# A change to a kernel

A Trainium2 kernel in Tile for eight cores. Each change is traced through the code before it is run; then its result is given, and at the end why.

## The inputs

From the reference program:

~~~python
D_MODEL = 1024
BATCH = 1
SEQ = 256
DEPTH = 2
N_MIXERS = 2
N_HEADS = 16
HEAD_DIM = D_MODEL // N_HEADS
MOBA_BLOCK = 256
MOBA_TOPK = 3
Q_CHUNK = 64
CONV_WIDTH = 31
D_FF = 2816
N_SUB = 3
N_ATTN = (DEPTH + 1) // 2
N_CONV = DEPTH // 2
EPS = 1e-6
kernel_name = "moba_conformer_conv_hybrid_adaln"
_drawn_inputs = setup_float32
def setup_float32(seed: int = 0) -> dict:
    key = jax.random.key(0)
    ks = jax.random.split(key, 24)
    D = D_MODEL
    nrm = lambda k, shape, fan_in: jax.random.normal(k, shape, jnp.float32) * (fan_in ** -0.5)
    small = lambda k, shape, s: jax.random.normal(k, shape, jnp.float32) * s
    return {
        "x": jax.random.normal(ks[0], (BATCH, SEQ, D), jnp.float32),
        "c": jax.random.normal(ks[1], (BATCH, D), jnp.float32),
        "norm_g": 1.0 + small(ks[2], (DEPTH, N_SUB, D), 0.02),
        "ada_w": nrm(ks[3], (DEPTH, D, N_SUB * 3 * D), D),
        "ada_b": small(ks[4], (DEPTH, N_SUB * 3 * D), 0.02),
        "ffn_w_in": nrm(ks[5], (DEPTH, 2, D, 2 * D_FF), D),
        "ffn_w_out": nrm(ks[6], (DEPTH, 2, D_FF, D), D_FF),
        "attn_w_qkv": nrm(ks[7], (N_ATTN, D, 3 * N_HEADS * HEAD_DIM), D),
        "attn_g_q": 1.0 + small(ks[8], (N_ATTN, HEAD_DIM), 0.02),
        "attn_g_k": 1.0 + small(ks[9], (N_ATTN, HEAD_DIM), 0.02),
        "attn_w_o": nrm(ks[10], (N_ATTN, N_HEADS * HEAD_DIM, D), N_HEADS * HEAD_DIM),
        "conv_w_pw1": nrm(ks[11], (N_CONV, D, 2 * D), D),
        "conv_b_pw1": small(ks[12], (N_CONV, 2 * D), 0.02),
        "conv_w_dw": nrm(ks[13], (N_CONV, CONV_WIDTH, D), CONV_WIDTH),
        "conv_b_dw": small(ks[14], (N_CONV, D), 0.02),
        "conv_ln_g": 1.0 + small(ks[15], (N_CONV, D), 0.02),
        "conv_ln_b": small(ks[16], (N_CONV, D), 0.02),
        "conv_w_pw2": nrm(ks[17], (N_CONV, D, D), D),
        "conv_b_pw2": small(ks[18], (N_CONV, D), 0.02),
    }
def setup_float32(seed=0):
    import zlib
    import numpy as np
    out = dict(_drawn_inputs(seed))
    spreads = {}
    factors = {'norm_g': 3.196,
     'attn_g_q': 8.0,
     'attn_g_k': 8.0,
     'conv_b_pw1': 8.0,
     'conv_b_dw': 6.927,
     'conv_ln_g': 8.0,
     'conv_ln_b': 8.0,
     'conv_b_pw2': 5.934}
    for name, (base, spread) in spreads.items():
        noise = np.random.default_rng([zlib.crc32(name.encode()), seed]).standard_normal(out[name].shape)
        drawn = base * np.exp(spread * noise) if base else spread * noise
        out[name] = __import__('jax').numpy.asarray(drawn.astype(out[name].dtype))
    for name, factor in factors.items():
        out[name] = (out[name] * factor).astype(out[name].dtype)
    return out
def setup_inputs():
    return {k: jnp.asarray(v).astype(jnp.bfloat16) for k, v in setup_float32(0).items()}
~~~

## The kernel

This version passes the check below. Lines that stand in the diff are not repeated here, as marked.

~~~python
import numpy as np
import concourse.bass as bass
from concourse import mybir
BF = mybir.dt.bfloat16
HF = mybir.dt.float16
F32 = mybir.dt.float32
I32 = mybir.dt.int32
ALU = mybir.AluOpType
ACT = mybir.ActivationFunctionType
AX = mybir.AxisListType
# ... lines 11 to 17 stand in the diff
        "ada_w": (None, ALL, None),
        "ffn_w_out": (None, None, ALL, None),
        "attn_w_o": (None, ALL, None),
        "conv_w_pw2": (None, ALL, None),
# ... lines 22 to 27 stand in the diff
    d = (k - 128 - q).astype(np.float32)
    d[d > 0] = -1e30
    slopes = np.array([2.0 ** (-8.0 * (h + 1) / 16) for h in range(16)], np.float32)
    sl = np.repeat(slopes.reshape(8, 1, 2), 128, axis=1).reshape(1024, 2)
    return d, np.ascontiguousarray(sl)
def kernel(tc, ins, outs):
    nc = tc.nc
    V, S, P, T = nc.vector, nc.scalar, nc.gpsimd, nc.tensor
    out = outs[0]
    dist_np, slope_np = alibi_tables()
    dist_d = nc.inline_tensor(dist_np, name="alibi_dist")
    slope_d = nc.inline_tensor(slope_np, name="alibi_slope")
    from contextlib import ExitStack
    with ExitStack() as st:
        W = st.enter_context(tc.sbuf_pool(name="wts", bufs=1))
        X = st.enter_context(tc.sbuf_pool(name="xch", bufs=1))
        K = st.enter_context(tc.sbuf_pool(name="wrk", bufs=2))
        PS = st.enter_context(tc.psum_pool(name="ps", bufs=1))
        def ps_up():
            return PS.tile([128, 512], F32, tag="up", bufs=4, name="ps_up")
# ... lines 48 to 57 stand in the diff
            src = ins["ada_w"][j // 3, :, (j % 3) * 3072:(j % 3) * 3072 + 3072]
            for v in range(3):
                if j == 0:
                    nc.scalar.dma_start(out=t[:, 1024 * v:1024 * v + 1024], in_=src[:, 1024 * v:1024 * v + 1024])
# ... lines 62 to 87 stand in the diff
            d = nc.sync.dma_start(out=out_, in_=in_)
            if len(chain) >= DEPTH:
                tc.add_manual_dep(d.ins, chain[-DEPTH].ins.name,
                                  mybir.DependencyInfo(mybir.DependencyClass.Sync, mybir.DependencyReason.DATA), reason="pace")
            chain.append(d)
        def load_wi(n):
            l, w = n // 2, n % 2
            t = W.tile([128, 8, 2, 352], BF, tag="wi", bufs=3, name=f"wi{n}")
            for kt in range(8):
                src = ins["ffn_w_in"][l, w, kt * 128:(kt + 1) * 128, :].rearrange("p (two f) -> p two f", two=2)
                bulk(t[:, kt], src[:, :, bass.ds(pid * 352, 352)])
# ... lines 99 to 115 stand in the diff
                src = ins["attn_w_qkv"][0, k4 * 256:(k4 + 1) * 256, :].rearrange("(kt p) f -> p kt f", p=128)
                bulk(wqkv[:, 2 * k4:2 * k4 + 2, m, :], src[:, :, bass.ds(pid * 128 + m * 1024, 128)])
        dist = W.tile([128, 256], F32, name="dist")
        bulk(dist[:], dist_d[:])
        wao = W.tile([128, 1024], BF, name="wao")
        bulk(wao[:], ins["attn_w_o"][0])
        load_ada(2)
        load_wi(1)
        load_wo(1)
        load_ada(3)
        load_wi(2)
        load_wo(2)
        load_ada(4)
        wp1 = W.tile([128, 8, 2, 128], BF, name="wp1")
        for k2 in range(2):
            for m in range(2):
                src = ins["conv_w_pw1"][0, k2 * 512:(k2 + 1) * 512, :].rearrange("(kt p) f -> p kt f", p=128)
                bulk(wp1[:, 4 * k2:4 * k2 + 4, m, :], src[:, :, bass.ds(pid * 128 + m * 1024, 128)])
        wp2 = W.tile([128, 1024], BF, name="wp2")
        bulk(wp2[:], ins["conv_w_pw2"][0])
# ... lines 136 to 153 stand in the diff
        rx_c = [X.tile([128, 8, 16], HF, name=f"rx_c{h}") for h in range(2)]
        rx_z = [X.tile([128, 8, 16], HF, name=f"rx_z{h}") for h in range(2)]
        rx_o = [X.tile([128, 1024], BF, name=f"rx_o{h}") for h in range(2)]
# ... lines 157 to 162 stand in the diff
            cc.wait_inc(s, inc, acquire=[dst[:]])
        c_t = W.tile([128, 1], F32, name="c_t")
        S.activation(c_t[:], c_raw[:], ACT.Tanh, scale=0.5)
        c_s = W.tile([128, 1], F32, name="c_s")
        V.tensor_scalar(c_s[:], c_t[:], 0.5, 0.5, ALU.mult, ALU.add)
        c_f = W.tile([128, 1], F32, name="c_f")
        V.tensor_tensor(c_f[:], c_s[:], c_raw[:], ALU.mult)
        c2 = W.tile([128, 2], HF, name="c2")
        V.tensor_copy(c2[:, 0:1], c_f[:])
        V.tensor_tensor(c2[:, 1:2], c_f[:], c2[:, 0:1], ALU.subtract)
        gp, shift, gate = [None] * 6, [None] * 6, [None] * 6
        def mods_send(j):
            pm = ps_s()
            for i in range(24):
                T.matmul(pm[:, 2 * i:2 * i + 2], ada[j][:, 128 * i:128 * i + 128], c2[:], start=True, stop=True)
            ms = K.tile([128, 24], F32, name="msend")
            V.tensor_reduce(ms[:], pm[:, 0:48].rearrange("p (c two) -> p c two", two=2), AX.X, ALU.add)
# ... lines 180 to 193 stand in the diff
            V.tensor_reduce(m[:], rx_m[j][:].rearrange("p r c -> p c r"), AX.X, ALU.add)
            V.tensor_tensor(m[:], m[:], b, ALU.add)
# ... lines 196 to 207 stand in the diff
            return t.rearrange("p (k a) -> p k a", k=8)
        xT = [W.tile([128, 128], F32, name=f"xT{h}") for h in range(2)]
        def load_xT():
# ... lines 211 to 348 stand in the diff
                    T.matmul(po[64 * hh:64 * hh + 64, 0:128], vS[kb][:, 64 * hh:64 * hh + 64], pts[:, hh * nk + kb, :],
# ... lines 350 to 499 stand in the diff
~~~

## The check

Each version is built for the chip and then run in the instruction-level simulator with its race detector on. The run must end, and the outputs must be finite and agree with the reference within bounds. A version can fail by a data race, a semaphore race, a deadlock, NaN or inf, wrong values, a read of memory that it has not written, or a refusal by the build. The simulator fills memory that was never written with NaN and refuses most reads of bytes that still belong to an earlier tile. Tile gives a tile its slot at its first write; tiles of one tag take their slots in the order in which the code first writes them, while other ready work may be reordered; a deadlock over slots is found when the kernel is built.

## Change 1, to the kernel above

~~~diff
--- before.py
+++ after.py
@@ -11,7 +11,9 @@
 G = [list(range(8))]
 ALL = ("core_a", "core_b", "hbm")
 EPS = 1e-6
+RS_MAGIC, RS_M, RS_N, RS_C = float(0x5F3759DF), -3.334442, 4.997493, 0.37550926
 DEPTH = 3
+MOD_GAP = (0, 8.0, 8.0, 8.0, 8.0, 8.0)
 def input_shard_spec():
     return {
         "c": (None, ALL),
@@ -22,6 +24,21 @@
         "conv_w_dw": (None, None, ALL),
         "conv_b_dw": (None, ALL),
     }
+def merge(chains):
+    ready = [t for t, _ in chains]
+    gens = [g for _, g in chains]
+    live = set(range(len(gens)))
+    free = 0.0
+    while live:
+        i = min(live, key=lambda k: (ready[k], k))
+        t = max(ready[i], free)
+        try:
+            pe, lat = gens[i].send(None)
+        except StopIteration:
+            live.discard(i)
+            continue
+        free = t + pe
+        ready[i] = free + lat
 def alibi_tables():
     q = np.arange(128)[:, None]
     k = np.arange(256)[None, :]
@@ -48,10 +65,13 @@
         def ps_y():
             return PS.tile([128, 512], F32, tag="y", bufs=2, name="ps_y")
         def ps_s():
-            return PS.tile([128, 512], F32, tag="s", bufs=2, name="ps_s")
-        pid = nc.sync.partition_id()
+            return PS.tile([128, 256], F32, tag="s", bufs=2, name="ps_s")
         c_raw = W.tile([128, 1], BF, name="c_raw")
         nc.scalar.dma_start(out=c_raw[:], in_=ins["c"][0, :].rearrange("(p o) -> p o", o=1))
+        st1 = W.tile([128, 128], BF, name="st1")
+        st2 = W.tile([128, 128], BF, name="st2")
+        nc.sync.dma_start(out=st1[0:72, :], in_=ins["ada_b"][0, :].rearrange("(r p) -> r p", p=128))
+        nc.sync.dma_start(out=st1[72:120, :], in_=ins["norm_g"].rearrange("l s (r p) -> (l s r) p", p=128))
         ada = []
         def load_ada(j):
             t = W.tile([128, 3072], BF, tag="ada", bufs=3, name="ada")
@@ -62,26 +82,17 @@
                 else:
                     bulk(t[:, 1024 * v:1024 * v + 1024], src[:, 1024 * v:1024 * v + 1024])
             ada.append(t)
+        load_ada(0)
+        pid = nc.sync.partition_id()
         x_raw = W.tile([32, 1024], BF, name="x_raw")
         for h in range(2):
             nc.sync.dma_start(out=x_raw[16 * h:16 * h + 16, :], in_=ins["x"][0, bass.ds(pid * 16 + 128 * h, 16), :])
-        st1 = W.tile([128, 128], BF, name="st1")
-        st2 = W.tile([128, 128], BF, name="st2")
-        nc.gpsimd.dma_start(out=st1[0:72, :], in_=ins["ada_b"][0, :].rearrange("(r p) -> r p", p=128))
-        nc.gpsimd.dma_start(out=st1[72:120, :], in_=ins["norm_g"].rearrange("l s (r p) -> (l s r) p", p=128))
         for i, nm in enumerate(("attn_g_q", "attn_g_k")):
-            for hh in range(2):
-                nc.gpsimd.dma_start(out=st1[120 + i:121 + i, 64 * hh:64 * hh + 64], in_=ins[nm][:, :])
-        nc.gpsimd.dma_start(out=st1[122:123, :], in_=ins["conv_b_dw"][:, :])
-        nc.sync.dma_start(out=st1[123:124, :], in_=ins["conv_b_pw1"][:, bass.ds(pid * 128, 128)])
-        nc.sync.dma_start(out=st1[124:125, :], in_=ins["conv_b_pw1"][:, bass.ds(pid * 128 + 1024, 128)])
-        nc.gpsimd.dma_start(out=st2[0:72, :], in_=ins["ada_b"][1, :].rearrange("(r p) -> r p", p=128))
-        nc.gpsimd.dma_start(out=st2[72:80, :], in_=ins["conv_ln_g"].rearrange("o (r p) -> (o r) p", p=128))
-        nc.gpsimd.dma_start(out=st2[80:88, :], in_=ins["conv_ln_b"].rearrange("o (r p) -> (o r) p", p=128))
-        nc.gpsimd.dma_start(out=st2[88:96, :], in_=ins["conv_b_pw2"].rearrange("o (r p) -> (o r) p", p=128))
-        nc.gpsimd.dma_start(out=st2[96:127, :], in_=ins["conv_w_dw"][0])
-        slope = W.tile([128, 2], F32, name="slope")
-        nc.sync.dma_start(out=slope[:], in_=slope_d[bass.ds(pid * 128, 128), :])
+            nc.sync.dma_start(out=st1[120 + i:121 + i, :].rearrange("o (u d) -> o u d", u=2),
+                              in_=ins[nm][:, None, :].broadcast_to([1, 2, 64]))
+        nc.sync.dma_start(out=st1[122:123, :], in_=ins["conv_b_dw"][:, :])
+        nc.sync.dma_start(out=st1[123:125, :],
+                          in_=ins["conv_b_pw1"].rearrange("o (m f) -> (o m) f", m=2)[:, bass.ds(pid * 128, 128)])
         wi, wo = [], []
         chain = []
         def bulk(out_, in_):
@@ -99,17 +110,33 @@
             wi.append(t)
         def load_wo(n):
             l, w = n // 2, n % 2
-            t = W.tile([128, 3, 1024], BF, tag="wo", bufs=3, name=f"wo{n}")
-            P.memset(t[0:32, 2, :], 0.0)
+            t = W.tile([128, 3, 1024], BF, tag="wo", bufs=4, name=f"wo{n}")
+            V.memset(t[0:32, 2, :], 0.0)
             src = ins["ffn_w_out"][l, w]
             bulk(t[:, 0, :], src[0:128, :])
             bulk(t[:, 1, :], src[128:256, :])
             bulk(t[32:128, 2, :], src[256:352, :])
             wo.append(t)
-        load_ada(0)
+        ident = W.tile([128, 128], HF, name="ident")
+        V.memset(ident[:], 0.0)
+        P.affine_select(out=ident[:], in_=ident[:], compare_op=ALU.not_equal, fill=1.0, base=0,
+                        pattern=[[-1, 128]], channel_multiplier=1)
+        ones = W.tile([128, 128], HF, name="ones")
+        V.memset(ones[:], 1.0)
+        epsr = W.tile([1, 256], F32, name="epsr")
+        V.memset(epsr[:], EPS)
+        oner = W.tile([1, 128], F32, name="oner")
+        V.memset(oner[:], 1.0)
         load_wi(0)
+        load_ada(1)
         load_wo(0)
-        load_ada(1)
+        nc.sync.dma_start(out=st2[0:72, :], in_=ins["ada_b"][1, :].rearrange("(r p) -> r p", p=128))
+        nc.sync.dma_start(out=st2[72:80, :], in_=ins["conv_ln_g"].rearrange("o (r p) -> (o r) p", p=128))
+        nc.sync.dma_start(out=st2[80:88, :], in_=ins["conv_ln_b"].rearrange("o (r p) -> (o r) p", p=128))
+        nc.sync.dma_start(out=st2[88:96, :], in_=ins["conv_b_pw2"].rearrange("o (r p) -> (o r) p", p=128))
+        nc.sync.dma_start(out=st2[96:127, :], in_=ins["conv_w_dw"][0])
+        slope = W.tile([128, 2], F32, name="slope")
+        nc.sync.dma_start(out=slope[:], in_=slope_d[bass.ds(pid * 128, 128), :])
         wqkv = W.tile([128, 8, 3, 128], BF, name="wqkv")
         for k4 in range(4):
             for m in range(3):
@@ -136,18 +163,6 @@
         load_ada(5)
         load_wi(3)
         load_wo(3)
-        ident = W.tile([128, 128], HF, name="ident")
-        P.memset(ident[:], 0.0)
-        P.affine_select(out=ident[:], in_=ident[:], compare_op=ALU.not_equal, fill=1.0, base=0,
-                        pattern=[[-1, 128]], channel_multiplier=1)
-        ones = W.tile([128, 128], HF, name="ones")
-        V.memset(ones[:], 1.0)
-        hsel = W.tile([128, 2], HF, name="hsel")
-        V.memset(hsel[:], 0.0)
-        V.memset(hsel[0:64, 0:1], 1.0)
-        V.memset(hsel[64:128, 1:2], 1.0)
-        identf = W.tile([128, 128], F32, name="identf")
-        V.tensor_copy(identf[:], ident[:])
         rx_m = [X.tile([128, 8, 24], F32, name=f"rx_m{j}") for j in range(6)]
         rx_h = [[X.tile([128, 8, 128], HF, name=f"rx_h{j}{h}") for h in range(2)] for j in range(6)]
         rx_y = [[X.tile([128, 8, 128], HF, name=f"rx_y{j}{h}") for h in range(2)] for j in range(6)]
@@ -157,6 +172,8 @@
         shared = rx_m + sum(rx_h, []) + sum(rx_y, []) + rx_c + rx_z + rx_o
         cc = st.enter_context(tc.collective(replica_groups=G, shared_outs=[t[:] for t in shared], sems=len(shared)))
         sem_of = {id(t): s for t, s in zip(shared, cc.sems)}
+        EN = mybir.EngineType
+        st.enter_context(tc.manual_schedule(engines={EN.PE, EN.Activation, EN.DVE, EN.Pool}))
         def send(dst, src, **kw):
             s = sem_of[id(dst)]
             inc = cc.remote_dma_broadcast_einops(dst[:], src, remote_sem=s, **kw)
@@ -180,14 +197,35 @@
             send(rx_m[j], ms[:], repeat="R p f -> S p R f")
         pst1 = W.tile([128, 128], F32, name="pst1")
         pst2 = W.tile([128, 128], F32, name="pst2")
+        hblk = W.tile([128, 128], HF, name="hblk")
+        identf = W.tile([128, 128], F32, name="identf")
+        bg2 = W.tile([128, 1], F32, name="bg2")
+        gqk = W.tile([128, 2], F32, name="gqk")
+        bias = W.tile([128, 2, 256], F32, name="bias")
+        diag = W.tile([128, 31, 128], HF, name="diag")
+        ub = W.tile([128, 288], HF, name="ub")
+        gb = W.tile([128, 8], F32, name="gb")
         def params1():
             p = ps_s()
             T.matmul(p[:, 0:125], st1[0:125, :], ident[0:125, 0:125], start=True, stop=True)
             S.copy(pst1[:, 0:125], p[:, 0:125])
+            V.tensor_scalar(pst1[:, 72:120], pst1[:, 72:120], RS_C, None, ALU.mult)
         def params2():
             p = ps_s()
             T.matmul(p[:, 0:127], st2[0:127, :], ident[0:127, 0:127], start=True, stop=True)
             S.copy(pst2[:, 0:127], p[:, 0:127])
+            V.tensor_scalar(pst2[:, 72:80], pst2[:, 72:80], RS_C, None, ALU.mult)
+            V.tensor_scalar(pst2[:, 96:127], pst2[:, 96:127], 0.5, None, ALU.mult)
+        def attn_prep():
+            for hh in range(2):
+                V.tensor_scalar(bias[:, hh, :], dist[:], slope[:, hh:hh + 1], -1.0, ALU.mult, ALU.mult)
+            V.tensor_scalar(gqk[:, 0:1], pst1[:, 120:121], -0.125 * RS_C, None, ALU.mult)
+            V.tensor_scalar(gqk[:, 1:2], pst1[:, 121:122], RS_C, None, ALU.mult)
+        dn = [0]
+        def mk_diag(n):
+            for t in range(dn[0], min(31, dn[0] + n)):
+                P.tensor_scalar(diag[:, t, :], ident[:], pst2[:, 96 + t:97 + t], None, ALU.mult)
+            dn[0] += n
         def mods_fin(j):
             b = (pst1 if j < 3 else pst2)[:, 24 * (j % 3):24 * (j % 3) + 24]
             m = W.tile([128, 24], F32, name=f"mod{j}")
@@ -196,12 +234,14 @@
             g = W.tile([128, 8], F32, name=f"gp{j}")
             V.scalar_tensor_tensor(g[:], m[:, 8:16], 1.0, pst1[:, 72 + 8 * j:80 + 8 * j], ALU.add, ALU.mult)
             gp[j], shift[j] = g, m[:, 0:8]
-            if j % 3 == 1:
+            if j == 1:
                 gate[j] = m[:, 16:24]
             else:
                 gt = W.tile([128, 8], F32, name=f"gt{j}")
                 V.tensor_scalar(gt[:], m[:, 16:24], 0.5, None, ALU.mult)
                 gate[j] = gt[:]
+            if j == 4:
+                V.tensor_tensor(gb[:], m[:, 16:24], pst2[:, 88:96], ALU.mult)
         def bc(a):
             return a[:, :, None].broadcast_to([128, 8, 16])
         def v3(t):
@@ -211,138 +251,144 @@
             p = ps_s()
             for kt in range(8):
                 T.matmul(p[:, 32 * kt:32 * kt + 32], x_raw[:, 128 * kt:128 * kt + 128], ident[0:32, 0:32], start=True, stop=True)
-            pv = p[:, 0:256].rearrange("p (k a) -> p k a", k=8)
+            pv = p[:].rearrange("p (k a) -> p k a", k=8)
             for h in range(2):
                 V.tensor_copy(v3(xT[h][:]), pv[:, :, 16 * h:16 * h + 16])
-        epst = W.tile([128, 1], F32, name="epst")
-        V.memset(epst[:], EPS)
-        def rstd_of(src, n, name):
-            v = K.tile([128, n], F32, name=name + "_v")
-            y = K.tile([128, n], F32, name=name + "_y")
-            S.activation(v[:], src, ACT.Ln, bias=epst[:])
-            S.activation(y[:], v[:], ACT.Exp, scale=-0.5)
+        def rsqrt(v, shape, name):
+            y = K.tile(shape, F32, name=name + "_y")
+            a = K.tile(shape, F32, name=name + "_a")
+            V.tensor_scalar(y[:].bitcast(I32), v.bitcast(I32), -0.5, RS_MAGIC, ALU.mult, ALU.add)
+            V.tensor_tensor(a[:], y[:], y[:], ALU.mult)
+            V.tensor_tensor(a[:], a[:], v, ALU.mult)
+            V.scalar_tensor_tensor(a[:], a[:], RS_M, a[:], ALU.add, ALU.mult)
+            V.scalar_tensor_tensor(y[:], a[:], RS_N, y[:], ALU.add, ALU.mult)
             return y
-        def norm_send(j, h):
-            x = xT[h]
+        stat = {}
+        def norm_a(j, h, x):
             sq = K.tile([128, 128], HF, name="sq")
-            S.activation(sq[:], x[:], ACT.Square, scale=1.0 / 32)
+            S.activation(sq[:], x, ACT.Square, scale=1.0 / 32)
             p = ps_s()
+            T.matmul(p[:, 0:16], oner[:], epsr[:, 0:16], start=True, stop=False)
             for kt in range(8):
-                T.matmul(p[:, 0:16], ones[:], sq[:, 16 * kt:16 * kt + 16], start=(kt == 0), stop=(kt == 7))
+                T.matmul(p[:, 0:16], ones[:], sq[:, 16 * kt:16 * kt + 16], start=False, stop=(kt == 7))
+            stat[h] = p
+        def norm_b(j, h, x):
             xg = K.tile([128, 128], F32, name="xg")
-            P.tensor_tensor(v3(xg[:]), v3(x[:]), bc(gp[j]), ALU.mult)
-            r = rstd_of(p[:, 0:16], 16, "rstd")
+            V.tensor_tensor(v3(xg[:]), v3(x), bc(gp[j]), ALU.mult)
+            return xg
+        def norm_c(j, h, xg, r):
             V.tensor_tensor(v3(xg[:]), v3(xg[:]), r[:, None, :].broadcast_to([128, 8, 16]), ALU.mult)
             hs = K.tile([128, 128], HF, name="hs", bufs=3)
             V.tensor_tensor(v3(hs[:]), v3(xg[:]), bc(shift[j]), ALU.add)
             send(rx_h[j][h], hs[:], repeat="R p f -> S p R f")
+        def resid(j, h):
+            p = ps_s()
+            T.matmul(p[:, 0:128], identf[:], xT[h][:], start=True, stop=False)
+            for r in range(8):
+                T.matmul(p[:, 0:128], ident[:], rx_y[j][h][:, r, :], start=False, stop=(r == 7))
+            x = p[:, 0:128]
+            xg = norm_b(j + 1, h, x)
+            norm_a(j + 1, h, x)
+            S.copy(xT[h][:], x)
+            yield 1.0, 0.2
+            r = rsqrt(stat[h][:, 0:16], [128, 16], "rs")
+            norm_c(j + 1, h, xg, r)
+            yield 0.0, 3.6
         def hk(j, h, kt):
             return rx_h[j][h][:].rearrange("p r (k a) -> p k r a", k=8)[:, kt]
-        def proj_send(j, h, lhs, rhs, nk):
+        def proj_send(j, h, g, lhs, rhs, nk):
             ys = K.tile([128, 8, 128], HF, name="ys", tag="ys", bufs=3)
-            for half in range(2):
-                py = ps_y()
-                for o in range(4):
-                    oo = half * 4 + o
+            yv = ys[:].rearrange("p s (k a) -> p k s a", k=8)
+            for q in range(4):
+                if q % 2 == 0:
+                    py = ps_y()
+                c0 = 256 * (q % 2)
+                for o in range(2):
                     for i in range(nk):
-                        T.matmul(py[:, 128 * o:128 * o + 128], lhs(i, oo), rhs(i), start=(i == 0), stop=(i == nk - 1))
-                dst = ys[:].rearrange("p s (k a) -> p k s a", k=8)[:, 4 * half:4 * half + 4]
-                src = py[:].rearrange("p (k s a) -> p k s a", k=4, s=8)
-                if half == 0:
-                    for o in range(4):
-                        S.activation(dst[:, o], src[:, o], ACT.Identity, scale=gate[j][:, o:o + 1])
-                else:
-                    V.tensor_tensor(ys[:].rearrange("p s (k a) -> p k s a", k=8)[:, 4:8], src,
-                                    gate[j][:, 4:8, None, None].broadcast_to([128, 4, 8, 16]), ALU.mult)
-            send(rx_y[j][h], ys[:], rearrange="R p S f -> S p R f")
-        def resid(j, h):
-            p = ps_s()
-            for r in range(8):
-                T.matmul(p[:, 0:128], ident[:], rx_y[j][h][:, r, :], start=(r == 0), stop=(r == 7))
-            V.tensor_tensor(xT[h][:], xT[h][:], p[:, 0:128], ALU.add)
+                        T.matmul(py[:, c0 + 128 * o:c0 + 128 * o + 128], lhs(i, 2 * q + o), rhs(i), start=(i == 0), stop=(i == nk - 1))
+                src = py[:, c0:c0 + 256].rearrange("p (k s a) -> p k s a", k=2, s=8)
+                na = (0, 2, 0, 1)[q]
+                for o in range(na):
+                    S.activation(yv[:, 2 * q + o], src[:, o], ACT.Identity, scale=g[:, 2 * q + o:2 * q + o + 1])
+                if na < 2:
+                    V.tensor_tensor(yv[:, 2 * q + na:2 * q + 2], src[:, na:2],
+                                    g[:, 2 * q + na:2 * q + 2, None, None].broadcast_to([128, 2 - na, 8, 16]), ALU.mult)
+                if q == 3:
+                    send(rx_y[j][h], ys[:], rearrange="R p S f -> S p R f")
+                yield 0.135 * nk, (2.3 if q == 3 else 0.0)
         OFF = (0, 128, 224)
-        gts = {}
-        def ffn_up(j, n, h):
+        def ffn(j, n, h):
             pa, pb = ps_up(), ps_up()
+            g = K.tile([128, 3, 128], HF, name="g")
             for two, pp in ((0, pa), (1, pb)):
                 for i in range(3):
                     for kt in range(8):
                         T.matmul(pp[:, 128 * i:128 * i + 128], wi[n][:, kt, two, OFF[i]:OFF[i] + 128], hk(j, h, kt),
                                  start=(kt == 0), stop=(kt == 7))
-            th = K.tile([128, 384], F32, name="th")
-            S.activation(th[:], pa[:, 0:384], ACT.Tanh, scale=0.5)
-            sg = K.tile([128, 384], F32, name="sg")
-            V.scalar_tensor_tensor(sg[:], th[:], 1.0, pa[:, 0:384], ALU.add, ALU.mult)
-            g = K.tile([128, 3, 128], HF, name="g")
+                    if i < 2:
+                        yield 0.54, 0.0
+                if two == 0:
+                    th = K.tile([128, 384], F32, name="th")
+                    S.activation(th[:], pa[:, 0:384], ACT.Tanh, scale=0.5)
+                    sg = K.tile([128, 384], F32, name="sg")
+                    V.scalar_tensor_tensor(sg[:], th[:], 1.0, pa[:, 0:384], ALU.add, ALU.mult)
+                    yield 0.54, 0.0
             V.scalar_tensor_tensor(g[:].rearrange("p i t -> p (i t)"), sg[:], 0.5, pb[:, 0:384], ALU.mult, ALU.mult)
-            gts[(j, h)] = g
-        def ffn_down(j, n, h):
-            g = gts[(j, h)]
-            proj_send(j, h, lambda i, o: wo[n][:, i, 128 * o:128 * o + 128], lambda i: g[:, i, :], 3)
-        bias = W.tile([128, 2, 256], F32, name="bias")
-        gq8 = W.tile([128, 1], F32, name="gq8")
-        def attn_prep():
-            for hh in range(2):
-                V.tensor_scalar(bias[:, hh, :], dist[:], slope[:, hh:hh + 1], None, ALU.mult)
-            V.tensor_scalar(gq8[:], pst1[:, 120:121], 0.125, None, ALU.mult)
+            yield 0.54, 0.8
+            yield from proj_send(j, h, gate[j], lambda i, o: wo[n][:, i, 128 * o:128 * o + 128], lambda i: g[:, i, :], 3)
         kT = [W.tile([128, 128], HF, name=f"kT{h}") for h in range(2)]
         vS = [W.tile([128, 128], HF, name=f"vS{h}") for h in range(2)]
         def attn(j, h):
             p = ps_up()
-            for m in range(3):
+            sq = K.tile([128, 256], HF, name="qsq")
+            for m in (1, 0):
                 for kt in range(8):
                     T.matmul(p[:, 128 * m:128 * m + 128], wqkv[:, kt, m, :], hk(j, h, kt), start=(kt == 0), stop=(kt == 7))
-            sq = K.tile([128, 256], HF, name="qsq", bufs=1)
-            S.activation(sq[:], p[:, 0:256], ACT.Square, scale=0.125)
+                S.activation(sq[:, 128 * m:128 * m + 128], p[:, 128 * m:128 * m + 128], ACT.Square, scale=0.125)
+                yield 0.54, 0.0
+            pvt = ps_s()
+            for kt in range(8):
+                T.matmul(pvt[:, 0:128], wqkv[:, kt, 2, :], hk(j, h, kt), start=(kt == 0), stop=(kt == 7))
+            vT = K.tile([128, 128], HF, name="vT")
+            S.copy(vT[:], pvt[:, 0:128])
             pm = ps_s()
-            for m in range(2):
-                T.matmul(pm[:, 2 * m:2 * m + 2], sq[:, 128 * m:128 * m + 128], hsel[:], start=True, stop=True)
-            r4 = rstd_of(pm[:, 0:4], 4, "r4")
-            L = K.tile([128, 4, 64], F32, name="L", bufs=1)
-            V.tensor_copy(L[:], r4[:, :, None].broadcast_to([128, 4, 64]))
-            pr = ps_s()
-            for m in range(2):
-                T.matmul(pr[:, 128 * m:128 * m + 128], L[:, 2 * m:2 * m + 2, :].rearrange("p a b -> p (a b)"), identf[:],
-                         start=True, stop=True)
-            rb = K.tile([128, 256], F32, name="rb", bufs=1)
-            S.copy(rb[:], pr[:, 0:256])
-            qT = K.tile([128, 128], HF, name="qT")
-            V.scalar_tensor_tensor(qT[:], p[:, 0:128], gq8[:], rb[:, 0:128], ALU.mult, ALU.mult)
-            V.scalar_tensor_tensor(kT[h][:], p[:, 128:256], pst1[:, 121:122], rb[:, 128:256], ALU.mult, ALU.mult)
-            vT = K.tile([128, 128], HF, name="vT")
-            S.copy(vT[:], p[:, 256:384])
+            T.matmul(pm[:], oner[:], epsr[:], start=True, stop=False)
+            T.matmul(pm[:], hblk[:], sq[:], start=False, stop=True)
             pv = ps_s()
             T.matmul(pv[:, 0:128], vT[:], ident[:], start=True, stop=True)
             S.copy(vS[h][:], pv[:, 0:128])
+            r = rsqrt(pm[:], [128, 256], "r4")
+            qT = K.tile([128, 128], HF, name="qT")
+            V.scalar_tensor_tensor(kT[h][:], p[:, 128:256], gqk[:, 1:2], r[:, 128:256], ALU.mult, ALU.mult)
+            V.scalar_tensor_tensor(qT[:], p[:, 0:128], gqk[:, 0:1], r[:, 0:128], ALU.mult, ALU.mult)
+            yield 1.3, 3.0
             nk = h + 1
+            sc = K.tile([128, 2, 128 * nk], F32, name=f"sc{h}", bufs=1)
+            mn = K.tile([128, 2], F32, name="mn")
+            pe = K.tile([128, 2, 128 * nk], HF, name=f"pe{h}", bufs=1)
+            sm = K.tile([128, 2], F32, name="sm")
+            rs = K.tile([128, 2], F32, name="rs2")
+            dg = K.tile([128, 2, 128], HF, name="dg")
             pcs = [ps_up(), ps_up()]
             for hh in range(2):
                 for kb in range(nk):
                     T.matmul(pcs[hh][:, 128 * kb:128 * kb + 128], qT[64 * hh:64 * hh + 64, :], kT[kb][64 * hh:64 * hh + 64, :],
                              start=True, stop=True)
-            sc = K.tile([128, 2, 128 * nk], F32, name=f"sc{h}", bufs=1)
-            mx = K.tile([128, 2], F32, name="mx")
-            nmx = K.tile([128, 2], F32, name="nmx")
+                V.tensor_tensor_reduce(sc[:, hh, :], pcs[hh][:, 0:128 * nk], bias[:, hh, 256 - 128 * nk:256], 1.0, 3e38,
+                                       ALU.add, ALU.min, mn[:, hh:hh + 1])
+                S.activation(pe[:, hh, :], sc[:, hh, :], ACT.Exp, scale=-1.0, bias=mn[:, hh:hh + 1], accum_out=sm[:, hh:hh + 1])
             for hh in range(2):
-                V.tensor_tensor_reduce(sc[:, hh, :], pcs[hh][:, 0:128 * nk], bias[:, hh, 256 - 128 * nk:256], 1.0, -3e38,
-                                       ALU.add, ALU.max, mx[:, hh:hh + 1])
-            V.tensor_scalar(nmx[:], mx[:], -1.0, None, ALU.mult)
-            pe = K.tile([128, 2, 128 * nk], HF, name=f"pe{h}", bufs=1)
-            sm = K.tile([128, 2], F32, name="sm")
-            for hh in range(2):
-                S.activation(pe[:, hh, :], sc[:, hh, :], ACT.Exp, bias=nmx[:, hh:hh + 1], accum_out=sm[:, hh:hh + 1])
-            rs = K.tile([128, 2], F32, name="rs")
-            V.reciprocal(rs[:], sm[:])
-            pn = K.tile([128, 2, 128 * nk], HF, name=f"pn{h}", bufs=1)
-            for hh in range(2):
-                V.tensor_scalar(pn[:, hh, :], pe[:, hh, :], rs[:, hh:hh + 1], None, ALU.mult)
+                V.reciprocal(rs[:, hh:hh + 1], sm[:, hh:hh + 1])
+                V.tensor_scalar(dg[:, hh, :], ident[:], rs[:, hh:hh + 1], None, ALU.mult)
+            yield 0.14 * nk, 2.0
             pt = ps_up()
+            pts = K.tile([128, 2 * nk, 128], HF, name=f"pts{h}", bufs=1)
             for hh in range(2):
                 for kb in range(nk):
                     i = hh * nk + kb
-                    T.matmul(pt[:, 128 * i:128 * i + 128], pn[:, hh, 128 * kb:128 * kb + 128], ident[:], start=True, stop=True)
-            pts = K.tile([128, 2 * nk, 128], HF, name=f"pts{h}", bufs=1)
+                    T.matmul(pt[:, 128 * i:128 * i + 128], pe[:, hh, 128 * kb:128 * kb + 128], dg[:, hh, :], start=True, stop=True)
             S.copy(pts[:].rearrange("p i t -> p (i t)"), pt[:, 0:256 * nk])
+            yield 0.14 * nk, 0.8
             po = ps_s()
             for hh in range(2):
                 for kb in range(nk):
@@ -350,150 +396,114 @@
                              start=(kb == 0), stop=(kb == nk - 1))
             o = K.tile([128, 128], HF, name="o")
             V.tensor_copy(o[:], po[:, 0:128])
-            proj_send(j, h, lambda i, oo: wao[:, 128 * oo:128 * oo + 128], lambda i: o[:], 1)
-        diag = W.tile([128, 31, 128], HF, name="diag")
-        ub = W.tile([128, 288], HF, name="ub")
-        bg2 = W.tile([128, 1], F32, name="bg2")
-        gb = W.tile([128, 8], F32, name="gb")
-        def conv_prep():
-            params2()
-            V.memset(ub[:, 0:30], 0.0)
-            V.tensor_scalar(bg2[:], pst1[:, 124:125], 0.5, None, ALU.mult)
-        dn = [0]
-        def mk_diag(n):
-            for t in range(dn[0], min(31, dn[0] + n)):
-                V.tensor_scalar(diag[:, t, :], ident[:], pst2[:, 96 + t:97 + t], 0.5, ALU.mult, ALU.mult)
-            dn[0] += n
-        def conv_a(j, h):
+            yield 0.14 * nk, 0.5
+            yield from proj_send(j, h, gate[j], lambda i, oo: wao[:, 128 * oo:128 * oo + 128], lambda i: o[:], 1)
+        def conv(j, h):
             p = ps_up()
+            th = K.tile([128, 128], F32, name="cth")
             for m in (1, 0):
                 for kt in range(8):
                     T.matmul(p[:, 128 * m:128 * m + 128], wp1[:, kt, m, :], hk(j, h, kt), start=(kt == 0), stop=(kt == 7))
-            th = K.tile([128, 128], F32, name="cth")
-            S.activation(th[:], p[:, 128:256], ACT.Tanh, scale=0.5, bias=bg2[:])
+                if m == 1:
+                    S.activation(th[:], p[:, 128:256], ACT.Tanh, scale=0.5, bias=bg2[:])
+                    yield 0.54, 0.0
             aa = K.tile([128, 128], F32, name="caa")
-            S.activation(aa[:], p[:, 0:128], ACT.Identity, bias=pst1[:, 123:124])
+            V.tensor_scalar(aa[:], p[:, 0:128], pst1[:, 123:124], None, ALU.add)
             V.scalar_tensor_tensor(ub[:, 30 + 128 * h:158 + 128 * h], th[:], 1.0, aa[:], ALU.add, ALU.mult)
+            yield 0.54, 0.9
             pc = ps_up()
             for t in range(31):
                 T.matmul(pc[:, 0:128], diag[:, t, :], ub[:, 128 * h + t:128 * h + t + 128], start=(t == 0), stop=(t == 30))
             cs = K.tile([128, 128], HF, name="cs")
             S.activation(cs[:], pc[:, 0:128], ACT.Identity, bias=pst1[:, 122:123])
             send(rx_c[h], cs[:].rearrange("p (s a) -> p s a", s=8), rearrange="R p S f -> S p R f")
-        def conv_b(j, h):
+            yield 2.1, 1.8
             u = rx_c[h]
             sq = K.tile([128, 8, 16], HF, name="usq")
             S.activation(sq[:], u[:], ACT.Square, scale=1.0 / 32)
-            p = ps_s()
+            ps = ps_s()
             for r in range(8):
-                T.matmul(p[:, 0:16], ones[:], u[:, r, :], start=(r == 0), stop=(r == 7))
-            for r in range(8):
-                T.matmul(p[:, 16:32], ones[:], sq[:, r, :], start=(r == 0), stop=(r == 7))
+                T.matmul(ps[:, 0:16], ones[:], u[:, r, :], start=(r == 0), stop=(r == 7))
             mean = K.tile([128, 16], F32, name="mean")
-            V.tensor_scalar(mean[:], p[:, 0:16], 1.0 / 1024, None, ALU.mult)
+            V.tensor_scalar(mean[:], ps[:, 0:16], 1.0 / 1024, None, ALU.mult)
+            z = K.tile([128, 8, 16], F32, name="z")
+            V.tensor_tensor(z[:], u[:], mean[:, None, :].broadcast_to([128, 8, 16]), ALU.subtract)
             m2 = K.tile([128, 16], F32, name="m2")
             V.tensor_tensor(m2[:], mean[:], mean[:], ALU.mult)
+            pq = ps_s()
+            for r in range(8):
+                T.matmul(pq[:, 0:16], ones[:], sq[:, r, :], start=(r == 0), stop=(r == 7))
             var = K.tile([128, 16], F32, name="var")
-            V.tensor_tensor(var[:], p[:, 16:32], m2[:], ALU.subtract)
-            r = rstd_of(var[:], 16, "lrstd")
-            z = K.tile([128, 8, 16], F32, name="z")
-            V.tensor_tensor(z[:], u[:], mean[:, None, :].broadcast_to([128, 8, 16]), ALU.subtract)
+            V.scalar_tensor_tensor(var[:], pq[:, 0:16], EPS, m2[:], ALU.add, ALU.subtract)
+            V.tensor_tensor(z[:], z[:], bc(pst2[:, 72:80]), ALU.mult)
+            r = rsqrt(var[:], [128, 16], "rs")
             V.tensor_tensor(z[:], z[:], r[:, None, :].broadcast_to([128, 8, 16]), ALU.mult)
-            V.tensor_tensor(z[:], z[:], bc(pst2[:, 72:80]), ALU.mult)
             V.tensor_tensor(z[:], z[:], bc(pst2[:, 80:88]), ALU.add)
-            th = K.tile([128, 8, 16], F32, name="zth")
-            S.activation(th[:], z[:], ACT.Tanh, scale=0.5)
-            V.scalar_tensor_tensor(z[:], th[:], 1.0, z[:], ALU.add, ALU.mult)
+            tz = K.tile([128, 8, 16], F32, name="zth")
+            S.activation(tz[:], z[:], ACT.Tanh, scale=0.5)
             zs = K.tile([128, 8, 16], HF, name="zs")
-            V.tensor_scalar(zs[:], z[:], 0.5, None, ALU.mult)
+            V.scalar_tensor_tensor(zs[:], tz[:], 1.0, z[:], ALU.add, ALU.mult)
             send(rx_z[h], zs[:], rearrange="R p S f -> S p R f")
             V.tensor_tensor(v3(xT[h][:]), v3(xT[h][:]), bc(gb), ALU.add)
-        def conv_c(j, h):
+            yield 0.6, 5.5
             zr = rx_z[h][:].rearrange("p r a -> p (r a)")
-            proj_send(j, h, lambda i, oo: wp2[:, 128 * oo:128 * oo + 128], lambda i: zr, 1)
+            yield from proj_send(j, h, gate[j], lambda i, oo: wp2[:, 128 * oo:128 * oo + 128], lambda i: zr, 1)
         def emit_out(h):
+            p = ps_s()
+            T.matmul(p[:, 0:128], identf[:], xT[h][:], start=True, stop=False)
+            for r in range(8):
+                T.matmul(p[:, 0:128], ident[:], rx_y[5][h][:, r, :], start=False, stop=(r == 7))
             xb = K.tile([128, 128], BF, name="xb")
-            V.tensor_copy(xb[:], xT[h][:])
+            V.tensor_copy(xb[:], p[:, 0:128])
+            yield 0.8, 0.4
             ob = K.tile([16, 1024], BF, name="ob", tag="ys", bufs=3)
-            for half in range(2):
-                p = ps_y()
-                for k in range(4):
-                    kt = half * 4 + k
-                    T.matmul(p[0:16, 128 * k:128 * k + 128], xb[:, 16 * kt:16 * kt + 16], ident[:], start=True, stop=True)
-                if half == 0:
-                    S.copy(ob[:, 0:512], p[0:16, :])
-                else:
-                    V.tensor_copy(ob[:, 512:1024], p[0:16, :])
+            for q in range(4):
+                if q % 2 == 0:
+                    po = ps_y()
+                c0 = 256 * (q % 2)
+                for k in range(2):
+                    kt = q * 2 + k
+                    T.matmul(po[0:16, c0 + 128 * k:c0 + 128 * k + 128], xb[:, 16 * kt:16 * kt + 16], ident[:], start=True, stop=True)
+                (V.tensor_copy if q % 2 else S.copy)(ob[:, 256 * q:256 * q + 256], po[0:16, c0:c0 + 256])
             send(rx_o[h], ob[:], repeat="R p f -> S (R p) f")
             nc.sync.dma_start(out=out[0, 128 * h:128 * h + 128, :], in_=rx_o[h][:])
+            yield 0.6, 0.0
+        def half(h):
+            for j in range(6):
+                if j == 1:
+                    yield from attn(j, h)
+                elif j == 4:
+                    yield from conv(j, h)
+                else:
+                    yield from ffn(j, (0, 0, 1, 2, 2, 3)[j], h)
+                if j < 5:
+                    yield from resid(j, h)
+            yield from emit_out(h)
+        def mods():
+            for j in range(1, 6):
+                mods_send(j)
+                yield 0.6, 4.0
+                if j == 1:
+                    params2()
+                    attn_prep()
+                    V.tensor_scalar(bg2[:], pst1[:, 124:125], 0.5, None, ALU.mult)
+                mods_fin(j)
+                mk_diag(8)
+                yield 0.0, MOD_GAP[j]
         mods_send(0)
         load_xT()
+        V.tensor_copy(identf[:], ident[:])
+        V.memset(hblk[:], 0.0)
+        V.memset(hblk[0:64, 0:64], 1.0)
+        V.memset(hblk[64:128, 64:128], 1.0)
+        V.memset(ub[:, 0:30], 0.0)
         params1()
-        conv_prep()
+        rs0 = []
+        for h in range(2):
+            norm_a(0, h, xT[h][:])
+            rs0.append(rsqrt(stat[h][:, 0:16], [128, 16], "rs"))
         mods_fin(0)
-        norm_send(0, 0)
-        norm_send(0, 1)
-        ffn_up(0, 0, 0)
-        mk_diag(8)
-        ffn_down(0, 0, 0)
-        mods_send(1)
-        ffn_up(0, 0, 1)
-        mods_fin(1)
-        attn_prep()
-        resid(0, 0)
-        norm_send(1, 0)
-        ffn_down(0, 0, 1)
-        mods_send(2)
-        attn(1, 0)
-        mods_fin(2)
-        resid(0, 1)
-        norm_send(1, 1)
-        mk_diag(8)
-        resid(1, 0)
-        norm_send(2, 0)
-        attn(1, 1)
-        mods_send(3)
-        ffn_up(2, 1, 0)
-        ffn_down(2, 1, 0)
-        mods_fin(3)
-        resid(1, 1)
-        norm_send(2, 1)
-        mk_diag(8)
-        ffn_up(2, 1, 1)
-        resid(2, 0)
-        norm_send(3, 0)
-        ffn_down(2, 1, 1)
-        mods_send(4)
-        ffn_up(3, 2, 0)
-        mods_fin(4)
-        V.tensor_tensor(gb[:], gate[4], pst2[:, 88:96], ALU.mult)
-        mk_diag(8)
-        resid(2, 1)
-        norm_send(3, 1)
-        ffn_down(3, 2, 0)
-        mods_send(5)
-        ffn_up(3, 2, 1)
-        mods_fin(5)
-        resid(3, 0)
-        norm_send(4, 0)
-        ffn_down(3, 2, 1)
-        conv_a(4, 0)
-        resid(3, 1)
-        norm_send(4, 1)
-        conv_b(4, 0)
-        conv_a(4, 1)
-        conv_c(4, 0)
-        conv_b(4, 1)
-        resid(4, 0)
-        norm_send(5, 0)
-        conv_c(4, 1)
-        ffn_up(5, 3, 0)
-        resid(4, 1)
-        norm_send(5, 1)
-        ffn_down(5, 3, 0)
-        ffn_up(5, 3, 1)
-        resid(5, 0)
-        emit_out(0)
-        ffn_down(5, 3, 1)
-        resid(5, 1)
-        emit_out(1)
+        for h in range(2):
+            xg = norm_b(0, h, xT[h][:])
+            norm_c(0, h, xg, rs0[h])
+        merge([(0.0, half(0)), (0.8, half(1)), (4.0, mods())])
~~~

### Trace

1. Hunks in order.
   - Constants `RS_*` and `MOD_GAP`; `merge`, which interleaves generators at build time.
   - `ps_s` becomes [128,256]. Small loads move to `nc.sync`; `pid` is taken later; `load_ada(0)` moves up.
   - `wo` goes to bufs=4 with `V.memset`. New tiles `epsr`, `oner`, `hblk`; `hsel` goes.
   - `manual_schedule` for PE, Activation, DVE and Pool.
   - `RS_C` and 0.5 are folded into `pst1`/`pst2`. `mk_diag` moves to Pool.
   - `gate[4]` is halved. `rstd_of` becomes `rsqrt`.
   - `norm_send` is split into `norm_a/b/c`, with `stat` held over a yield.
   - Projection goes by quarters; attention signs flip; conv is merged; the static order is replaced by `merge`.

2. Early names. `load_ada(0)` runs before `bulk` exists, but j == 0 takes `nc.scalar.dma_start`. `pid` precedes its first use, the `x_raw` load. `st1` rows 0–71, 72–119, 120, 121, 122 and 123–124 are all written, and the matmul reads 0:125. `st2` rows 0–126 are written and 0:127 read. No byte is left unwritten.

3. Does SBUF still fit with the fourth `wo`?
   - W: ada 18432, wi 33792, wo 24576, wqkv 6144, dist 1024, wao 2048, wp1 4096, wp2 2048, diag 7936, bias 2048, x_raw 2048, and about 8.2 KB of small tiles: about 112416.
   - X: rx_m 4608, rx_h 24576, rx_y 24576, c and z 1024, rx_o 4096: 58880.
   - K: ys 6144, th and sg 6144, the r4 pair 4096, g 1536, the rest about 19200: about 37120.
   - Total about 208416. The Trainium skill's SBUF page gives about 208 KiB usable (212992), so about 4.5 KB remains. PSUM is 4+2+2 = 8 banks.

4. Can a weight load block an in-order engine? Four `wo` loads use four slots, so no early `V.memset` waits. `ada(3)` waits for `mods_send(0)`, `ada(4)` for `mods_send(1)`, `ada(5)` for `mods_send(2)`, `wi(3)` for ffn 0. What each of those needs from the sync queue (`wi0`, `ada1`, `wqkv`, `dist`, `ada2` among it) stands earlier on that queue. No cycle.

5. Does `merge` reach `mods_fin(j)` before `gp[j]` is used? A late one would give None.
   - h0 starts at 0 and h1 at 0.8, alternating 0.54 segments. mods, ready at 4.0, gets PE at 4.86–5.46 and is ready again at 9.46.
   - h0's q3 ends at 9.51 (ready 11.81). `mods_fin(1)` is emitted at 9.915, and `resid(0,0)` at 11.81.
   - mods is next ready at 17.915: `mods_send(2)` at 18.49, `mods_fin(2)` at 23.09; `resid(1,0)` comes at 31.69.
   - `mods_fin(3)` at 35.69, before `resid(2)` at 49.565. `mods_fin(4)` at 48.43, before `resid(3)`. `mods_send(5)` comes once mods is ready at 56.43, during ffn 3, and `mods_fin(5)` about 4 later.
   - `mk_diag(8)` has covered 31 taps by `mods_fin(4)`, before conv. `params2()` precedes the first `mk_diag`.

6. Tag `s`, two slots, engines in written order. `resid(0,0)` takes p0 and stat0; `resid(0,1)` at 12.81 comes before h0's `rsqrt`. p1 takes p0's slot. stat1's first write is the `oner` matmul, needing p1 or stat0 released. Is that circular? p1's readers are `norm_b` on DVE, and Square and `S.copy(xT[h][:], x)` on ACT; none needs stat1. ACT and DVE proceed, and the slot frees.

7. With both stats live, a `mods_send` there would deadlock: its `tensor_reduce` would sit on DVE ahead of the `rsqrt` that frees a slot. The windows are 12.81–13.81, 32.69–33.75 and 50.565–51.565. mods is ready at 17.915, 35.69 and 56.43, outside all three; its last send precedes `resid(3)`. Not reached.

8. Attention with one stat live uses a single slot for pvt, pm, pv in turn. pvt frees by `S.copy(vT)`. pm frees by `rsqrt(pm)`, which has no DVE op waiting for pv ahead of it. conv's ps frees by `mean`, before pq. Tag `up`: at most pa, pb per half, four in all; attention's p is freed by kT/qT before `pcs` needs it. Tag `y`: one py per half.

9. SBUF slots over yields, among others: `xg`, `g`, `sg`, `qsq`, `dg`, `cth` are one per half with bufs=2; `ys` has three; `rs0` holds two `rs_y`. All suffice.

10. `rsqrt`: the integer view times -0.5 plus the magic, in fp32, rounds by tens of units on a pattern near 1e9, harmless. For a = 1 the polynomial gives 1-3.334442+4.997493 = 2.663051, times RS_C 1.0000. For a = 0.93: 1.0369 against 1.03695. Each use carries RS_C once: `pst1[72:120]`, `pst2[72:80]`, both `gqk` columns. Each V instruction has at most one PSUM tensor input, and PSUM reads may be any dtype.

11. EPS: the K=1 matmul of `oner` and `epsr` starts the group with 1e-6 on all partitions, and the rest accumulate with start=False. No other start falls in that bank while the group is open.

12. Attention: q carries -0.125 and bias -1, so sc is minus the score, `min` gives minus the maximum, and Exp with scale -1 and bias mn gives exp(s - max). Masked entries are hugely positive in sc and go to 0. pe.T @ diag(rs) gives normalised [k,q]. `hblk` sums per head.

13. Halves: zs lacks 0.5 and `gate[4]` gains it; `gb` uses the unhalved `m[:, 16:24]`. `ub` is twice the GLU, and 0.5 moved into `pst2[:, 96:127]`. Consistent.

14. Bank conflicts: in `proj_send` DVE reads one half of a bank whose other half PE writes next. Tile orders any same-bank pair of two engines within one tile, so this is slow, not racy. `start=True` clears only bits, and the earlier group is complete.

15. Sends: each rx buffer and semaphore is still used once, in an order identical on all cores. The engine that runs `cc.wait_inc` is not visible.

16. No fault was found. The riskiest access is stat1's slot claim in `resid`, closed by `S.copy(xT[h][:], x)` releasing p1 without needing stat1, and by mods staying outside the windows. The small SBUF margin comes next. The forecast is a pass.

Verdict before the run: it passes the check (chance of passing: 81 in 100).

### Result

The version passed the check.

## Why change 1 passed

A near version deadlocked:

~~~text
concourse.bass_interp.DeadlockException: Deadlock detected!
Tile qsq_738 (needed by I-747, InstActivation from kernel.py::348) is waiting for a slot of tag 'qsq' (without tag= or offset=, a tile's tag is its name) of pool 'wrk' (bufs=1); all of that tag's slots are held by qsq_727.
If the tiles on a line above must be live at the same time, raise bufs= for their tag or give some of them another tag.
Core 0, ins I-793, InstActivation from kernel.py::348 deadlocked waiting for instruction I-747, InstActivation from kernel.py::348 to start in instruction I-793
[cut]
~~~

From that version to this one:

~~~diff
--- before.py
+++ after.py
@@ -206,5 +206,4 @@
         ub = W.tile([128, 288], HF, name="ub")
         gb = W.tile([128, 8], F32, name="gb")
-        gh4 = W.tile([128, 8], F32, name="gh4")
         def params1():
             p = ps_s()
@@ -342,5 +341,5 @@
         def attn(j, h):
             p = ps_up()
-            sq = K.tile([128, 256], HF, name="qsq", bufs=1)
+            sq = K.tile([128, 256], HF, name="qsq")
             for m in (1, 0):
                 for kt in range(8):
@@ -484,5 +483,4 @@
             for j in range(1, 6):
                 mods_send(j)
-                mk_diag(8)
                 yield 0.6, 4.0
                 if j == 1:
@@ -491,4 +489,5 @@
                     V.tensor_scalar(bg2[:], pst1[:, 124:125], 0.5, None, ALU.mult)
                 mods_fin(j)
+                mk_diag(8)
                 yield 0.0, MOD_GAP[j]
         mods_send(0)
~~~

The easiest place to break is the `yield 0.54, 0.0` inside `for m in (1, 0)` of `attn`: it leaves `sq` half written while `merge` emits the other half's work. Run by hand, `merge` emits half 0's m=1 at 17.41–17.95, half 1's m=1 at 17.95–18.49, `mods_send(2)` at 18.49–19.09, and only then half 0's m=0. Both `qsq` tiles are therefore live at once. `sq = K.tile([128, 256], HF, name="qsq")` takes two slots from `K`'s `bufs=2`, so both fit.

The near version kept `bufs=1`. Likely `qsq_727` is half 0's tile, I-747 half 1's first write and I-793 half 0's second. I-747 needs the slot. That slot is released only after the `hblk` matmul, which reads both parts of `qsq_727` and so needs I-793. I-793 stands behind I-747 on Activation, which `manual_schedule` keeps in written order. The message states the slot rule; the written order comes from the code.

The kernel before the change also had `bufs=1`, but `attn(1, 0)` was emitted whole before `attn(1, 1)`, with one Square over `p[:, 0:256]`.

The near version's early `mk_diag(8)` also reads `pst2` before `params2()` at j = 1; that fault was not run.

On a chip. No chip run of this version is shown, and a pass in the simulator leaves that open.

The trace in hindsight. The forecast was right. Step 9 decided it: it lists `qsq` among tiles "one per half with bufs=2", which is the real protection, though it never drew the two Activation writes interleaving, and step 16 named stat1's slot claim as the riskiest place instead.

Step 7 is slightly false: the window "32.69–33.75" starts at 32.75, when `resid(1,1)` is emitted; 32.69 is where `resid(1,0)` ends. `mods_send(3)` at 31.09–31.69 still lies outside it. Its list of ready times is also not the list of sends: 35.69 is `mods_fin(3)`, which takes no `s` slot, and the sends due at 31.09 and 43.69 are missing; `mods_send(4)` at 43.83–44.43 lies outside the windows too. Step 2's "No byte is left unwritten" holds only for the bytes that are read: `st1` rows 125–127 and `st2` row 127 stay unwritten.

The other times and the polynomial values recount correctly. Step 3 rested on a guess for the small tiles. Step 15 presumes an engine that runs `cc.wait_inc`, which is false: by default the call itself only declares that the semaphore will gain a count, and it runs on no engine and holds none; this core's later accesses of the `acquire=` buffer wait. The pass settles, for the simulator, the doubts over space and the `s` slots.

To carry over. When a change turns straight-line code into interleaved generators on engines kept in written order, check for each tile written on both sides of a yield that its tag has a slot for every generator that can be inside that span at once.
